# A change to a kernel

A Trainium2 kernel in raw Bass. Each change is traced through the code before it is run; then its result is given, and at the end why.

## The inputs

From the reference program:

~~~python
D_MODEL = 1024
BATCH = 1
SEQ = 256
DEPTH = 2
GRID_W = 64
HEAD_DIM = 64
ROPE_THETA = 10000.0
PLE_DIM = 256
NORM_EPS = 1e-6
NEG_INF = -1e30
Q_BLOCK = 128
A_HEADS = 4
A_Q_RANK = 256
A_KV_RANK = 128
A_NOPE = 64
A_ROPE = 32
A_V = 64
B_HEADS = 4
B_KV_HEADS = 2
C_PATTERNS = ((128, 1), (512, 4), (2048, 16))
C_HEADS_PER_GROUP = 4
C_BLOCK = 64
D_HEADS = 4
D_KV_HEADS = 2
D_HALF_WINDOW = 128
D_BLOCK = 128
N_BRANCHES = 4
BRANCH_WIDTH = 256
A_COLS = A_Q_RANK + A_KV_RANK + A_ROPE
B_COLS = (B_HEADS + 2 * B_KV_HEADS) * HEAD_DIM
C_COLS = len(C_PATTERNS) * 3 * C_HEADS_PER_GROUP * HEAD_DIM
D_COLS = (D_HEADS + 2 * D_KV_HEADS) * HEAD_DIM
GATE_COLS = N_BRANCHES * D_MODEL
IN_COLS = A_COLS + B_COLS + C_COLS + D_COLS + GATE_COLS
SPLIT_POINTS = (A_COLS, A_COLS + B_COLS, A_COLS + B_COLS + C_COLS, A_COLS + B_COLS + C_COLS + D_COLS)
D_FF = 4096
N_EXPERTS = 8
TOP_K = 2
MOE_FF = 3584
MOE_BLOCK = 128
N_DENSE = (DEPTH + 1) // 2
N_MOE = DEPTH // 2
def setup_inputs(seed: int = 0) -> dict:
    key = jax.random.key(seed)
    ks = iter(jax.random.split(key, 32))
    f32 = jnp.float32
    def w(shape, fan_in):
        return jax.random.normal(next(ks), shape, f32) * (fan_in ** -0.5)
    def gain(shape):
        return 1.0 + 0.05 * jax.random.normal(next(ks), shape, f32)
    return {
        "x": jax.random.normal(next(ks), (BATCH, SEQ, D_MODEL), f32),
        "p": jax.random.normal(next(ks), (DEPTH, BATCH, SEQ, PLE_DIM), f32),
        "w_in": w((DEPTH, D_MODEL, IN_COLS), D_MODEL),
        "a_qa_g": gain((DEPTH, A_Q_RANK)),
        "a_kva_g": gain((DEPTH, A_KV_RANK)),
        "a_w_uq": w((DEPTH, A_Q_RANK, A_HEADS * (A_NOPE + A_ROPE)), A_Q_RANK),
        "a_w_ukv": w((DEPTH, A_KV_RANK, A_HEADS * (A_NOPE + A_V)), A_KV_RANK),
        "b_q_g": gain((DEPTH, HEAD_DIM)),
        "b_k_g": gain((DEPTH, HEAD_DIM)),
        "d_sink": 0.5 * jax.random.normal(next(ks), (DEPTH, D_HEADS), f32),
        "w_branch": w((DEPTH, N_BRANCHES, BRANCH_WIDTH, D_MODEL), BRANCH_WIDTH),
        "w_out": w((DEPTH, D_MODEL, D_MODEL), D_MODEL),
        "mix_pre_g": gain((DEPTH, D_MODEL)),
        "mix_post_g": gain((DEPTH, D_MODEL)),
        "ffn_pre_g": gain((DEPTH, D_MODEL)),
        "ffn_post_g": gain((DEPTH, D_MODEL)),
        "ffn_w_gate": w((N_DENSE, D_MODEL, D_FF), D_MODEL),
        "ffn_w_up": w((N_DENSE, D_MODEL, D_FF), D_MODEL),
        "ffn_w_down": w((N_DENSE, D_FF, D_MODEL), D_FF),
        "router_w": w((N_MOE, D_MODEL, N_EXPERTS), D_MODEL),
        "router_b": 0.01 * jax.random.normal(next(ks), (N_MOE, N_EXPERTS), f32),
        "moe_w_gate": w((N_MOE, N_EXPERTS, D_MODEL, MOE_FF), D_MODEL),
        "moe_w_up": w((N_MOE, N_EXPERTS, D_MODEL, MOE_FF), D_MODEL),
        "moe_w_down": w((N_MOE, N_EXPERTS, MOE_FF, D_MODEL), MOE_FF),
        "ple_w_proj": w((DEPTH, PLE_DIM, D_MODEL), PLE_DIM),
        "ple_w_gate": w((DEPTH, D_MODEL, D_MODEL), D_MODEL),
        "ple_post_g": gain((DEPTH, D_MODEL)),
    }
def setup_inputs(seed=0):
    import zlib
    import numpy as np
    out = dict(_drawn_inputs(seed))
    spreads = {}
    factors = {'d_sink': 3.395, 'router_b': 8.0}
    for name, (base, spread) in spreads.items():
        noise = np.random.default_rng([zlib.crc32(name.encode()), seed]).standard_normal(out[name].shape)
        drawn = base * np.exp(spread * noise) if base else spread * noise
        out[name] = __import__('jax').numpy.asarray(drawn.astype(out[name].dtype))
    for name, factor in factors.items():
        out[name] = (out[name] * factor).astype(out[name].dtype)
    return out
~~~

## The kernel

This version passes the check below. Parts that the changes do not touch are left out, as marked.

~~~python
from contextlib import ExitStack
import numpy as np
import concourse.bass as bass
from concourse import mybir
ALU = mybir.AluOpType
ACT = mybir.ActivationFunctionType
AX = mybir.AxisListType
F32 = mybir.dt.float32
F32R = mybir.dt.float32r
I32 = mybir.dt.int32
P = 128
D_MODEL, SEQ, DEPTH = 1024, 256, 2
NT = SEQ // P
NK = D_MODEL // P
# ... lines 15 to 29 left out
RING = 6
SLOT = 2048
WORK = 26432
# ... lines 33 to 62 left out
        half = dim // 2
# ... lines 64 to 74 left out
WIDE_Z = [(B0, 512), (A0, B0 - A0), (D0, 512), (C0, 512)]
NARROW_Z = [(c, 256) for c in range(C0 + 512, D0, 256)]
def mixer_steps():
    zn = [("z", s) for s in NARROW_Z]
    steps = [("z", WIDE_Z[0]), ("norm_b",)] + [("z", s) for s in WIDE_Z[1:3]] + [("square_a",), ("z", WIDE_Z[3])]
# ... lines 80 to 120 left out
GROUPS = UNITS // GROUP
# ... lines 122 to 127 left out
def pv_places():
    after = {}
    for n, s in enumerate(MIXER):
# ... lines 131 to 133 left out
        after[n] = n
        if follows[0] in ("swap", "more", "score"):
# ... lines 136 to 154 left out
def statistics():
# ... lines 156 to 162 left out
    return {k: n for n, k in enumerate(order)}
STAT = statistics()
def exchange_uses():
# ... lines 166 to 171 left out
    for layer in range(DEPTH):
# ... lines 173 to 192 left out
        if layer % 2:
            for t in range(NT):
# ... lines 195 to 197 left out
                if t == 0:
                    add(layer, "proj", 0, 0)
                    add(layer, "proj", 0, 1)
            add(layer, "rank")
        else:
            for t, half in ((0, 0), (0, 1), (1, 0), (1, 1)):
                add(layer, "proj", t, half)
    return {u: n for n, u in enumerate(uses)}, beside_units
def exchange_banks():
    last, bank_of, prior = {0: None, 1: None, 2: None}, [], []
    before_units = {}
    for (layer, *name), n in USE.items():
# ... lines 210 to 212 left out
        bank = UP if name == ["proj", 1, 1] else min(allowed, key=lambda b: -1 if last[b] is None else last[b])
# ... lines 214 to 220 left out
UP = 2
# ... lines 222 to 224 left out
class Count:
    def __init__(self, sem, at=0):
        self.sem, self.at = sem, at
    def up(self, ins):
        ins.then_inc(self.sem, 1)
        self.at = self.at + 1
# ... lines 231 to 234 left out
def last_x_count(which, t, half):
    if which == 1:
        return X_COUNT(DEPTH - 1, 1, 0) + 2 * t + half
    return X_COUNT(DEPTH - 1, 1, 0) + 2 * NT + (t and 1 + half)
HALF_SQUARES = {(0, "ple", 1): 0, (DEPTH - 1, "fpost", 0): 1, (DEPTH - 1, "ple", 1): 2}
HALVES = [slice(0, 512), slice(512, 1024)]
def PARAMS(layer):
    return 16 * (11 * (layer + 1) + 3)
def wait_from(eng, sem, value):
    if not isinstance(value, int) or value > 0:
        eng.wait_ge(sem, value)
# ... lines 246 to 251 stand in the diff
        self.down_done, self.first_tile_done = sem("ff_down_done"), sem("ff_down_first_tile_done")
class ExpertPass:
    def __init__(self, sem, tag, slots, loads0):
        self.slots, self.loads0 = slots, loads0
        self.first_row = 0 if tag == "moe" else N_EXPERTS
        self.up_gate_hi, self.up_gate_split = sem(f"{tag}_up_gate_hi_ready"), sem(f"{tag}_up_gate_split")
        self.up_gate_used = sem(f"{tag}_up_gate_used")
        self.down_hi, self.down_split = sem(f"{tag}_down_hi_ready"), sem(f"{tag}_down_split")
        self.silu_ready = sem(f"{tag}_silu_ready")
        self.hidden_ready, self.turned = sem(f"{tag}_hidden_ready"), sem(f"{tag}_hidden_turned")
        self.turned_hi, self.turned_split = sem(f"{tag}_turned_hi_ready"), sem(f"{tag}_turned_split")
        self.down_done = sem(f"{tag}_down_done")
# ... lines 264 to 278 left out
def ring_plan():
    plan, at, loops = {}, 0, {}
    for layer in range(DEPTH):
        for s in MIXER:
# ... lines 283 to 286 left out
            if s[0] == "fill" and s[1] % 8 == 0:
                b = BRANCH_ID[BRANCH_ORDER[s[1] // 8]]
                for i in range(4):
                    plan[at] = (layer, "gate", b, i)
# ... lines 291 to 305 left out
FF_BLOCKS = 2 * CW // P
# ... lines 307 to 310 left out
def trunk(nc, args):
# ... lines 312 to 316 left out
    with ctx:
# ... lines 318 to 325 left out
        def sem(name):
            return ctx.enter_context(nc.semaphore(name))
# ... lines 328 to 333 left out
        hT = sb("hT", [P, NK, SEQ])
        work_at = place[0]
        work = sb("work", [P, WORK])
        def rounded(name, at, shape):
            return nc.alloc_sbuf_tensor_at(name, shape, F32R, offset=work_at + 4 * at)
# ... lines 339 to 346 left out
        rtr_w = sb("rtr_w", [P, NK, 8])
# ... lines 348 to 364 left out
        def carve(start=0):
            at = [start]
            def take(n):
                at[0] += n
                assert at[0] <= WORK
                return work[:, at[0] - n:at[0]]
# ... lines 371 to 379 left out
        take(NK * SEQ)
        oT = take(NK * SEQ)
        post_tmp = oT.rearrange("p (t d) -> p t d", t=NT)
        oT = oT.rearrange("p (b s) -> p b s", b=NK)
# ... lines 384 to 392 left out
        zT_hi = nc.alloc_sbuf_tensor_at("zT_hi", [P, NK, SEQ], F32R, offset=hT_at)
        zT_lo = rounded("zT_lo", 13376, [P, NK, SEQ])
        z_hi_w = rounded("z_hi_w", 15424, [P, 2, SLOT])
        on_qa, on_heads, on_kc = [rounded(f"narrow_hi{at}", at, [P, NK, CW]) for at in (7488, 16448, 19520)]
        NARROW_HI = [on_qa, on_kc, on_heads, on_kc, on_heads, on_kc, on_heads]
        gate_hi_low = rounded("gate_hi_low", 12096, [P, 2, 512])[:, :, :]
        gate_hi_b = rounded("gate_hi_b", 0, [P, NT, GATE0])[:, :, B0:C0]
        late_gate_hi = rounded("late_gate_hi", 1024, [P, 3, 2, 512])
        up_gate_hi_w = rounded("up_gate_hi_w", 0, [P, 4, SLOT])
        ple_tmp = work[:, 2048:4096].rearrange("p (t d) -> p t d", t=NT)
        weight_hi_w = rounded("weight_hi_w", 5120, [P, 4, SLOT])
        junk = work[:, 4096:4096 + D_MODEL]
        down_hi_w = rounded("down_hi_w", 8192, [P, 2, SLOT])
        down_lo_w = rounded("down_lo_w", 12288, [P, 2, SLOT])
        hidden_hi = rounded("hidden_hi", 16384, [P, 4, SEQ])
        hidden_lo = rounded("hidden_lo", 17408, [P, 4, SEQ])
        first_gate_lo = nc.alloc_sbuf_tensor_at("first_gate_lo", [P, SLOT], F32R, offset=cn_at + 4 * CONST_AT["mask"])
        take = carve(18432)
        hidden = take(2 * SEQ)
        silu = take(4 * SEQ)
        e_hidden, e_silu = hidden[:, 0:ECW], silu[:, 0:ECW]
        hidden = hidden.rearrange("p (n s) -> p n s", n=2)
        silu = silu.rearrange("p (n s) -> p n s", n=4)
# ... lines 416 to 421 stand in the diff
        back_sb = work[:, 13312:17408].rearrange("p (t n d) -> p t n d", t=NT, n=2)
        take = carve(25088)
        p_sb = take(NT * PLE_DIM).rearrange("p (t c) -> p t c", t=NT)
        pleT = take(2 * SEQ).rearrange("p (k s) -> p k s", k=2)
        halved = hT[:, :, :].rearrange("p k s -> p (k s)").rearrange("p (t d) -> p t d", t=NT)
        halved_1 = work[:, 25088:26112]
        first_part = p_sb.rearrange("p t c -> p (t c)")
        second_part = work[:, 19456:19968]
        ple_hi_0 = rounded("ple_hi_0", 0, [P, SLOT])
        fsum, second_rows = xn, work[:, 23040:25088].rearrange("p (t d) -> p t d", t=NT)
        last_y_hi, last_y_lo = rounded("last_y_hi", 25088, [P, D_MODEL]), rounded("last_y_lo", 22016, [P, D_MODEL])
        last_spread = rounded("last_spread", 18432 + 6 * SEQ, [P, SEQ])
        proj_w = work[:, 13376:15424].rearrange("p (k c) -> p k c", k=2)
# ... lines 435 to 438 left out
        first = take(NT * 8).rearrange("p (t e) -> p t e", t=NT)
# ... lines 440 to 451 left out
        ps = ctx.enter_context(nc.psum_tensor("ps", [P, 8, 512], F32))
        O_BANK = ps[:, 3, 0:SEQ].rearrange("p (h s) -> p h s", h=2)
        def acc(t):
            return ps[:, 4 + 2 * t:6 + 2 * t, :]
        GATE_BANK, TURN_BANK, UP_BANK, SPREAD_BANK = (ps[:, b, :] for b in range(4))
        BACK = [ps[:, 2:4, :], ps[:, 6:8, :]]
        GATHER = [ps[:, 6, :], ps[:, 7, :]]
# ... lines 459 to 485 left out
        half_ple_done, half_gate, half_prod, half_rows = [sem(f"second_tile_first_half_{n}") for n in ("ple", "gate", "product", "rows")]
# ... lines 487 to 506 left out
        ffn = FeedForward(sem)
# ... lines 508 to 513 left out
        def expert_lo(run, b, j):
            if run is main_pass and isinstance(b, int) and (b, j) == (0, 0):
# ... lines 516 to 519 left out
        def turn_banks(layer, kind, t):
            return ps[:, 0:2, :] if (layer, kind, t) == (DEPTH - 1, "xt", 0) else acc(t)
        def product_parts(parts, weights):
            return list(enumerate(((parts[0], weights[0]), (parts[0], weights[1]), (parts[1], weights[0]))))
# ... lines 524 to 533 left out
        def stream_slot(layer, n):
# ... lines 535 to 537 left out
            return WHERE[(layer, "gate", BRANCH_ID[BRANCH_ORDER[order]], c // 2)], c % 2
# ... lines 539 to 567 left out
        def _(sp):
            w_in_v = [w_in[l].rearrange("(k p) c -> p k c", p=P) for l in range(DEPTH)]
            def load(pos, after_over=False):
# ... lines 571 to 594 left out
                if prior >= 0:
# ... lines 596 to 601 left out
                    elif kind == "ple":
                        n = r[0]
                        if n == 2:
                            sp.wait_ge(ffn.down_split, 2 * FF_BODIES - 1)
                        else:
                            sp.wait_ge(ffn.gu_ready, N_FFN_BLOCKS - (2 if n < 2 else 0))
# ... lines 608 to 613 left out
            def loop_ended(run):
                if run is ffn:
                    sp.wait_ge(ffn.gu_ready, N_FFN_BLOCKS)
                    sp.wait_ge(ffn.down_split, 2 * FF_BODIES)
# ... lines 618 to 620 left out
            def ffn_loads(body):
                for i in range(2):
                    for j in range(3):
# ... lines 624 to 628 left out
                        elif j < 2:
                            sp.wait_ge(ffn.gu_ready, (body - 1) * FF_BLOCKS + 2 * (i + 1))
                        else:
                            sp.wait_ge(ffn.down_split, (body - 1) * 2 + i + 1)
# ... lines 633 to 688 left out
            for layer in range(DEPTH):
# ... lines 690 to 703 left out
                else:
                    all_expert_loads(main_pass)
                    sp.wait_ge(overflow_ready, 1)
                    more = sp.value_load(overflow[0:1, 0:1], min_val=0, max_val=1)
# ... lines 708 to 722 left out
        def _(pool):
# ... lines 724 to 778 left out
            for layer in range(DEPTH):
# ... lines 780 to 809 left out
                if layer % 2:
# ... lines 811 to 824 left out
                    more = pool.value_load(overflow[0:1, 0:1], min_val=0, max_val=1)
# ... lines 826 to 841 left out
        def _(pe):
            mm = nc.tensor.matmul
# ... lines 844 to 848 left out
            def emptied(layer, *name):
                pe.wait_ge(ex_done, USE[(layer,) + name] + 1)
# ... lines 851 to 857 left out
            def wide_product(layer, bank, i, half, t):
# ... lines 859 to 861 left out
                hi, lo = [a.rearrange("p (k c) -> p k c", k=4) for a in (z_hi_w[:, half, :], ring_lo[:, pos % RING, :])]
# ... lines 863 to 882 left out
            def split_product(layer, kind, i, t, halves=range(2)):
                pos = WHERE[(layer, kind, i)]
                pe.wait_ge(weight_split, weight_number(layer, kind, i) + 1)
                hi, lo = [w.rearrange("p (k c) -> p k c", k=2) for w in (weight_place(layer, kind, i), ring_lo[:, pos % RING, :])]
                for k in range(2):
                    for n, (a, w) in enumerate(((hT_hi, hi), (hT_hi, lo), (hT_lo, hi))):
                        for half in halves:
                            m = mm(acc(t)[:, half, :], a[:, 2 * i + k, t * P:(t + 1) * P], w[:, k, half * 512:(half + 1) * 512],
                                   start=(i == k == n == 0), stop=(i == 3 and k == 1 and n == 2))
                return m
            def gate_part(layer, u, t):
# ... lines 894 to 896 left out
                hi, lo = gate_hi(u), stream_lo(layer, len(NARROW_Z) + u)
                for k in range(2):
                    for n, (a, w) in product_parts((zT_hi, zT_lo), (hi, lo)):
                        m = mm(ps[:, 6 + t, :], a[:, 2 * kp + k, t * P:(t + 1) * P], w[:, k, :],
                               start=(kp == k == n == 0), stop=(kp == GROUP - 1 and k == 1 and n == 2))
                return m
            def up_part(layer, group, t):
# ... lines 904 to 914 left out
                bank = ps[:, 3 if last else UP, :]
                for k in range(2):
                    m = mm(bank, oT[:, 2 * branch + k, t * P:(t + 1) * P], wb[:, k, blk * 512:(blk + 1) * 512],
# ... lines 918 to 926 left out
            def swap(layer, item):
# ... lines 928 to 943 left out
                for u, g in enumerate(groups):
                    bank = bank_for(layer, "swap", item, u)
                    for i, b in enumerate(g):
# ... lines 947 to 961 left out
            def score(layer, j, b, h, g):
                n = SETS * layer + SET0[j] + g
                wait_from(pe, score_read, n)
                for i in range(1 + g):
                    for t in range(NT):
                        q, k = score_operands(b, h, g + i, t)
                        to = ps[:, 4 + t, i * P:(i + 1) * P] if g else ps[:, 4 + t, 0:SEQ]
                        m = mm(to, q, k, start=True, stop=True)
# ... lines 970 to 976 left out
            def head_values(layer, j, b, h):
                if h % 2 == 0:
                    pair = (len(JOBS) * layer + j) // 2
                    wait_from(pe, o_done, pair)
                for g in range(NSETS[b]):
                    emptied(layer, "turn", j, g)
                    n = SETS * layer + SET0[j] + g
                    for i in range(2):
                        for t in range(NT):
                            v = values(b, h, 0, i) if g == 0 else values(b, h, 1 + i, t)
                            m = mm(O_BANK[t * HD:(t + 1) * HD, h % 2, :], v, pT[:, n % NPT, i, t * P:(t + 1) * P],
                                   start=(g == i == 0), stop=(g == NSETS[b] - 1 and i == 1))
                    m.then_inc(pv_done, 1)
# ... lines 990 to 1006 stand in the diff
                    if j in (0, 2):
                        pe.wait_ge(ffn.down_split, 2 * body + j // 2 + 1)
                    jj = j % 4
                    down_product(acc, tiles, jj, first, last).then_inc(done, 1)
                if more == "end":
                    gate_up(0)
                    down(-1)
                    for j in range(FF_BLOCKS - 1):
                        gate_up(j + 1)
                        down(j, tiles=(0,), done=ffn.first_tile_done)
                    down(FF_BLOCKS - 1, tiles=(0,), done=ffn.first_tile_done, last=True)
# ... lines 1018 to 1024 left out
                if more is not None:
                    down(-1)
                gate_up(1)
                down(0, first=more is None)
# ... lines 1029 to 1032 left out
            def down_product(to, tiles, j, first, last):
                hi, lo = [w[:, j // 2, :].rearrange("p (k c) -> p k c", k=2) for w in (down_hi_w, down_lo_w)]
                for t in tiles:
                    for n, (a, w) in enumerate(((hidden_hi, hi), (hidden_hi, lo), (hidden_lo, hi))):
                        for half in range(2):
                            m = mm(to(t)[:, half, :], a[:, j, t * P:(t + 1) * P],
                                   w[:, j % 2, half * 512:(half + 1) * 512], start=first and n == 0, stop=last and n == 2)
                return m
            def turn_tokens(run, e):
                pe.wait_ge(run.rows_in, 16 * (e if run is main_pass else e + 1))
# ... lines 1043 to 1047 left out
            def gather_first(run):
                pe.wait_ge(first_picked, 1)
                pe.wait_ge(xn_done, 2 * NT * DEPTH)
                for half in range(2):
                    for i in range(4):
                        c = (4 * half + i) * P
                        for t in range(NT):
                            m = mm(GATHER[half][:, i * P:(i + 1) * P], xn[:, t, c:c + P], pick[:, t, :],
                                   start=(t == 0), stop=(t == NT - 1))
                    m.then_inc(run.gathered, 1)
            def expert_turn(run, b):
                pe.wait_ge(run.hidden_ready, b + 1)
# ... lines 1060 to 1063 left out
            def expert_down(run, b, first=False, last=False):
                pe.wait_ge(run.turned_split, b + 1)
                for j in range(E_BLOCKS):
# ... lines 1067 to 1069 left out
                    if j % 2:
                        m.then_inc(run.down_done, 1)
            def expert_chunk(run):
                def chunk(b, e, c):
                    no_chunk_before = isinstance(b, int) and b == 0
                    no_expert_before = isinstance(e, int)
                    def product(bank, j):
# ... lines 1077 to 1080 left out
                        hi = up_gate_hi_w[:, j, :].rearrange("p (k c) -> p k c", k=4)
                        lo = expert_lo(run, b, j).rearrange("p (k c) -> p k c", k=4)
                        for k in range(4):
                            for n, (xs, w) in enumerate(((tokens_hi, hi), (tokens_hi, lo), (tokens_lo, hi))):
                                m = mm(bank, xs[:, 4 * half + k, :], w[:, k, :], start=(half == k == n == 0),
                                       stop=(half == 1 and k == 3 and n == 2))
                        m.then_inc(run.up_gate_used, 1)
                    wait_from(pe, run.silu_ready, b)
# ... lines 1089 to 1101 left out
                    wait_from(pe, run.hidden_ready, b)
# ... lines 1103 to 1105 left out
            def experts(run):
                if run is main_pass:
# ... lines 1108 to 1111 left out
            def last_down(run):
                last = ALL_CHUNKS - 1
                expert_turn(run, last)
                if run is main_pass:
# ... lines 1116 to 1118 left out
            def down_by_halves(run, b):
                pe.wait_ge(run.turned_split, b + 1)
                for half in range(2):
                    for j in range(E_BLOCKS):
                        if half == 0 and j % 2 == 0:
                            pe.wait_ge(run.down_split, 2 * b + j // 2 + 1)
                        hi, lo = [w[:, j // 2, :].rearrange("p (k c) -> p k c", k=2) for w in (down_hi_w, down_lo_w)]
# ... lines 1126 to 1128 left out
                    m.then_inc(run.down_done, 1)
# ... lines 1130 to 1187 left out
            for layer in range(DEPTH):
                if layer == 0:
                    turn_split_tile(layer, "pre", xn, 0)
                for step_number, s in enumerate(MIXER):
                    if s[0] == "z":
                        c, w = s[1]
                        if s[1] in WIDE_Z:
                            i = WIDE_Z.index(s[1])
                            banks = [bank_for(layer, "z", c, t) for t in range(NT)]
                            if i == 0:
# ... lines 1198 to 1202 left out
                                wide_product(layer, banks[0], i, 1, 0).then_inc(ex_ready, 1)
# ... lines 1204 to 1214 left out
                        else:
# ... lines 1216 to 1218 left out
                            hi, lo = NARROW_HI[n], stream_lo(layer, n)
# ... lines 1220 to 1228 left out
                    elif s[0] == "project_a":
                        emptied(layer, "swap", "An", 1)
                        pe.wait_ge(params_in, PARAMS(layer))
                        for t in range(NT):
# ... lines 1233 to 1237 left out
                            mm(bank, lowT[:, 2, t * P:(t + 1) * P], w_ukv[:, :], start=True, stop=True).then_inc(ex_ready, 1)
# ... lines 1239 to 1330 left out
                else:
# ... lines 1332 to 1337 left out
                    mm(bank[:, 16:24], ones, chosen[:, 1, :], start=False, stop=True).then_inc(ex_ready, 1)
                    experts(main_pass)
                    pe.wait_ge(overflow_ready, 1)
                    more = pe.value_load(overflow[0:1, 0:1], min_val=0, max_val=1)
# ... lines 1342 to 1357 left out
        def _(act):
            copy, activation = nc.scalar.copy, nc.scalar.activation
            def taken(layer, *name):
                n = USE[(layer,) + name]
                act.wait_ge(ex_ready, n + 1)
                return ps[:, BANK_OF[n], :]
# ... lines 1364 to 1371 left out
            def turned_tile(layer, kind, t):
                for b in range(2):
                    bank = taken(layer, kind, t, b).rearrange("p (i s) -> p i s", i=4)
                    copy(hT[:, 4 * b:4 * b + 4, t * P:(t + 1) * P], bank).then_inc(ex_done, 1)
            def tile_his(layer, kind, t):
                to = zT_hi if kind == "pre" else hT_hi
                for b in range(2):
                    act.wait_ge(tile_turned, tile_number(layer, kind, t, b) + 1)
                    copy(to[:, 4 * b:4 * b + 4, t * P:(t + 1) * P], turn_banks(layer, kind, t)[:, b, :].rearrange("p (i s) -> p i s", i=4))\
# ... lines 1381 to 1386 left out
            def merged_his(layer, blk, t):
                bank = taken(layer, "merged", blk, t).rearrange("p (i s) -> p i s", i=4)
                activation(hT_hi[:, 4 * blk:4 * blk + 4, t * P:(t + 1) * P], bank, ACT.Copy, scale=0.5).then_inc(merged_hi, 1)
            def gate_tanh(layer, group, t):
# ... lines 1391 to 1397 left out
                activation(egate[:, t, :], ps[:, 6 + t, :], ACT.Tanh, scale=half_rstd[:, layer, t:t + 1]).then_inc(egate_done, 1)
# ... lines 1399 to 1402 left out
            def z_his(layer, i, half):
# ... lines 1404 to 1411 left out
                copy(wide(z_hi_w[:, half, :]), wide(slot_of(pos))).then_inc(z_hi, 1)
            def stream_his(layer, n):
# ... lines 1414 to 1427 left out
                if u < 0:
                    copy(NARROW_HI[n][:, :, :], stream_full(layer, n)).then_inc(stream_hi, 1)
                else:
                    copy(gate_hi(u), stream_full(layer, n)).then_inc(stream_hi, 1)
            def weight_his(layer, kind, i):
                pos = WHERE[(layer, kind, i)]
                loaded(act, pos)
                copy(weight_place(layer, kind, i), slot_of(pos)).then_inc(weight_hi, 1)
            def swapped(layer, item):
                if item in ("Aq", "Ak"):
                    for u in range(2):
                        bank = taken(layer, "swap", item, u)
                        dst = qaT if item == "Aq" else kaT
                        copy(dst[0:A_QK, 2 * u:2 * u + 2, :], bank[0:A_QK, :].rearrange("p (h s) -> p h s", h=2)).then_inc(ex_done, 1)
                elif item == "An":
                    for u, (a, n) in enumerate(((0, 2), (2, 1))):
                        bank = taken(layer, "swap", item, u)
                        copy(lowT[:, a:a + n, :], bank[:, 0:n * SEQ].rearrange("p (h s) -> p h s", h=n)).then_inc(ex_done, 1)
                elif item[-1] == "q":
                    to = qT if item[0] in "BD" else qcT[:, 2 * int(item[1]):2 * int(item[1]) + 2, :]
                    bank = taken(layer, "swap", item, 0)
                    copy(to[:, :, :], bank.rearrange("p (h s) -> p h s", h=2)).then_inc(ex_done, 1)
                else:
# ... lines 1451 to 1454 left out
                    ins = copy(to[:, a:a + n, :], keys)
                    if a == 0:
                        for half in range(2):
                            r, other = slice(half * HD, (half + 1) * HD), slice((1 - half) * HD, (2 - half) * HD)
                            ins = copy(to[r, n:2 * n, :], keys[other])
                    ins.then_inc(ex_done, 1)
            def up_gate_his(i, body):
                for n in range(2):
                    j = 3 * i + n
                    act.wait_ge(slot_in[ring_slot(j)], ((LOOPS[0] + j) // RING + 1 + body) * 16)
                    copy(up_gate_hi_w[:, 2 * i + n, :], ring[:, ring_slot(j), :]).then_inc(ffn.up_gate_hi, 1)
            def silus(body, last=False):
                block0 = body * FF_BLOCKS
                for j in range(FF_BLOCKS):
                    if j % 2 == 0:
                        n = 3 * (j // 2) + 2
# ... lines 1471 to 1479 stand in the diff
                        up_gate_his(0, body + 1)
            def expert_his(run, b, j):
                slot = expert_slot(j)
                act.wait_ge(run.slots[slot], (run.loads0[j] + 1 + b) * 16)
                if run is main_pass and isinstance(b, int) and (b, j) == (1, 0):
                    act.wait_ge(run.up_gate_used, 1)
                if j < 4:
                    copy(up_gate_hi_w[:, j, :], ring[:, slot, :]).then_inc(run.up_gate_hi, 1)
                else:
                    wait_from(act, run.down_done, 2 * (b - 1) + j - 3)
                    copy(down_hi_w[:, j - 4, :], ring[:, slot, :]).then_inc(run.down_hi, 1)
            def expert_silu(run, b):
                act.wait_ge(run.up_gate_used, 4 * b + 2)
                wait_from(act, run.hidden_ready, b)
                activation(e_silu, GATE_BANK, ACT.Silu).then_inc(run.silu_ready, 1)
            def turned_his(run, b):
                act.wait_ge(run.turned, b + 1)
                copy(hidden_hi[:, :, 0:CAP], TURN_BANK.rearrange("p (j n) -> p j n", j=E_BLOCKS)).then_inc(run.turned_hi, 1)
            def tokens(run, b, e, half, first):
# ... lines 1499 to 1501 left out
                copy(tokens_hi[:, 4 * half:4 * half + 4, :], GATHER[half].rearrange("p (k n) -> p k n", k=4)).then_inc(run.tokens_hi, 1)
            def fetch_rows(run, e):
                act.dma_start(token_rows, by_expert[run.first_row + e]).then_inc(run.rows_in, 16)
            def keep_result(run, e):
                act.wait_ge(run.down_done, 2 * (e + 1) * E_CHUNKS)
                copy(y_sb, acc(0).rearrange("p b c -> p (b c)")).then_inc(run.y_ready, 1)
                act.wait_ge(run.y_ready, e + 1)
                act.dma_start(by_expert[run.first_row + e], y_sb).then_inc(run.y_stored, 16)
            def expert_chunk(run):
                def chunk(b, e, c):
                    no_chunk_before = isinstance(b, int) and b == 0
                    no_expert_before = isinstance(e, int)
                    split_before = no_chunk_before and run is main_pass
# ... lines 1515 to 1521 left out
                    if c == 2:
                        if no_expert_before and run is main_pass:
# ... lines 1524 to 1528 left out
                    down_split_before = run is main_pass and isinstance(b, int) and b == 1
# ... lines 1530 to 1553 left out
            def last_result_his(half):
                act.wait_ge(main_pass.down_done, 2 * ALL_CHUNKS - 1 + half)
                copy(last_y_hi[:, half * 512:(half + 1) * 512], acc(0)[:, half, :]).then_inc(last_hi, 1)
# ... lines 1557 to 1598 left out
            def plain_turned(layer):
                copy(pleT, taken(layer, "pt").rearrange("p (k s) -> p k s", k=2)).then_inc(ex_done, 1)
            def plain_part(layer, to, t, half):
                activation(to[:, t, half * 512:(half + 1) * 512], taken(layer, "proj", t, half), ACT.Copy, scale=0.5)                    .then_inc(ex_done, 1)
            for layer in range(DEPTH):
# ... lines 1604 to 1612 left out
                for s in MIXER:
# ... lines 1614 to 1637 left out
                    elif s[0] == "project_a":
                        for t in range(NT):
# ... lines 1640 to 1642 left out
                            copy(qa_sb[:, t, :], bank[:, 0:384]).then_inc(ex_done, 1)
                            bank = taken(layer, "kva", t)
                            copy(kva[:, t, :], bank).then_inc(ex_done, 1)
# ... lines 1646 to 1656 left out
                    elif s[0] == "turn":
                        _, j, b, h = s
                        for g in range(NSETS[b]):
# ... lines 1660 to 1662 left out
                            copy(pT[:, n % NPT, :, :], bank.rearrange("p (k s) -> p k s", k=NT)).then_inc(ex_done, 1)
# ... lines 1664 to 1702 left out
                for t in range(NT):
# ... lines 1704 to 1710 left out
                    if t == 1 and layer % 2:
                        logits_out()
                        activation(first_part, taken(layer, "proj", 0, 0), ACT.Copy, scale=0.5).then_inc(ex_done, 1)
# ... lines 1714 to 1718 left out
                if layer % 2:
                    activation(second_part, taken(layer, "proj", 0, 1), ACT.Copy, scale=0.5).then_inc(ex_done, 1)
                turned_input(layer, 1)
                if layer % 2 == 0:
# ... lines 1723 to 1728 left out
                    act.wait_ge(ffn.first_tile_done, FF_BLOCKS)
# ... lines 1730 to 1732 left out
                    act.wait_ge(ffn.down_done, N_FFN_BLOCKS)
                    square((layer, "fpost", 1), acc(1).rearrange("p b c -> p (b c)"), junk)
                    copy(halved_1, halved[:, 1, :]).then_inc(second_half_moved, 1)
                else:
# ... lines 1737 to 1741 left out
                    copy(rank, bank[:, 0:24].rearrange("p (t e) -> p t e", t=3)).then_inc(ex_done, 1)
                    expert_his(main_pass, 0, 3)
                    act.wait_ge(ex_done, USE[(1, "proj", 0, 1)] + 1)
# ... lines 1745 to 1750 left out
                    more = act.value_load(overflow[0:1, 0:1], min_val=0, max_val=1)
                    with act.If(more <= 0):
# ... lines 1753 to 1756 left out
                        copy(last_spread[:, :], SPREAD_BANK[:, 0:SEQ]).then_inc(last_spread_ready, 1)
# ... lines 1758 to 1770 left out
                    with act.Else():
# ... lines 1772 to 1777 left out
                        copy(last_spread[:, :], SPREAD_BANK[:, 0:SEQ]).then_inc(last_spread_ready, 1)
# ... lines 1779 to 1800 left out
        def _(dve):
# ... lines 1802 to 1839 left out
            def tile_los(layer, kind, t):
                hi, lo = (zT_hi, zT_lo) if kind == "pre" else (hT_hi, hT_lo)
# ... lines 1842 to 1859 left out
            def gate_block(layer, group, t):
# ... lines 1861 to 1867 left out
                up = ps[:, 3 if group == GROUPS - 1 and t == 1 else UP, :]
# ... lines 1869 to 1887 left out
            def rotate(src, dst, table, t, heads, groups):
# ... lines 1889 to 1900 left out
                if dst is None:
# ... lines 1902 to 1968 left out
            def softmax(layer, j, b, h):
# ... lines 1970 to 1974 left out
                for g in range(NSETS[b]):
                    k = SETS * layer + SET0[j] + g
                    dve.wait_ge(scored, k + 1)
                    for t in range(NT):
                        s = ps[:, 4 + t, 0:SEQ]
# ... lines 1980 to 1986 left out
                    if b == "C" and g == 0 and odd_unit_before(j, b) is not None:
# ... lines 1988 to 1998 left out
                if b != "C" and odd_unit_before(j, b) is not None:
# ... lines 2000 to 2008 left out
            def up_gate_los(i, body):
                for n in range(2):
                    slot = ring_slot(3 * i + n)
                    dve.wait_ge(ffn.up_gate_hi, 4 * body + 2 * i + n + 1)
                    v.tensor_tensor(ring_lo[:, slot, :], ring[:, slot, :], up_gate_hi_w[:, 2 * i + n, :], ALU.subtract)\
                        .then_inc(ffn.up_gate_split, 1)
            def hiddens(body, last=False):
                block0 = body * FF_BLOCKS
                for j in range(FF_BLOCKS):
                    if j % 2 == 0:
                        dve.wait_ge(ffn.down_hi, body * 2 + j // 2 + 1)
                        wait_from(dve, ffn.down_done, block0 + j - 2)
# ... lines 2021 to 2034 stand in the diff
                    if j == 2 and not last:
                        up_gate_los(0, body + 1)
            def expert_los(run, b, j):
                slot = expert_slot(j)
                if j < 4:
                    dve.wait_ge(run.up_gate_hi, 4 * b + j + 1)
                    v.tensor_tensor(expert_lo(run, b, j), ring[:, slot, :], up_gate_hi_w[:, j, :], ALU.subtract)\
                        .then_inc(run.up_gate_split, 1)
                else:
                    dve.wait_ge(run.down_hi, 2 * b + j - 3)
                    wait_from(dve, run.down_done, 2 * (b - 1) + j - 3)
                    v.tensor_tensor(down_lo_w[:, j - 4, :], ring[:, slot, :], down_hi_w[:, j - 4, :], ALU.subtract)\
                        .then_inc(run.down_split, 1)
            def expert_hidden(run, b):
                dve.wait_ge(run.silu_ready, b + 1)
                dve.wait_ge(run.up_gate_used, 4 * b + 4)
                wait_from(dve, run.turned, b)
                v.tensor_tensor(e_hidden, e_silu, UP_BANK, ALU.mult).then_inc(run.hidden_ready, 1)
            def turned_los(run, b):
                dve.wait_ge(run.turned_hi, b + 1)
                v.tensor_tensor(hidden_lo[:, :, 0:CAP], TURN_BANK.rearrange("p (j n) -> p j n", j=E_BLOCKS),
                                hidden_hi[:, :, 0:CAP], ALU.subtract).then_inc(run.turned_split, 1)
# ... lines 2057 to 2065 left out
            def find_rows():
# ... lines 2067 to 2069 left out
                for n, onehot in enumerate((first, second)):
# ... lines 2071 to 2073 left out
            def last_pick():
# ... lines 2075 to 2080 left out
                for n, onehot in enumerate((first, second)):
# ... lines 2082 to 2118 left out
            def ple_ends(layer):
# ... lines 2120 to 2143 left out
                for part in HALVES:
                    ins = v.scalar_tensor_tensor(out=x[:, 1, part], in0=ple_tmp[:, 1, part], scalar=rstd[:, k:k + 1], in1=x[:, 1, part],
# ... lines 2146 to 2254 left out
            for layer in range(DEPTH):
# ... lines 2256 to 2264 left out
                for s in MIXER:
# ... lines 2266 to 2286 left out
                    elif s[0] == "norm_a":
                        r = stage(layer, "An")
                        for t in range(NT):
                            for kind, a, w in (("low_q", 0, A_Q_RANK), ("low_kv", A_Q_RANK, A_KV_RANK)):
                                k = STAT[(layer, kind, t)]
                                dve.wait_ge(rstd_done, STAT[(layer, "low_kv", NT - 1)] + 1)
                                ins = v.scalar_tensor_tensor(out=r[:, t, a:a + w], in0=z[:, t, a:a + w], scalar=rstd[:, k:k + 1],
# ... lines 2294 to 2321 left out
                for t in range(NT):
                    dve.wait_ge(mix_done, NT * layer + t + 1)
                    if t == 1 and layer % 2 == 0:
                        n = USE[(layer, "pt")]
                        dve.wait_ge(ex_ready, n + 1)
                        v.tensor_copy(pleT, ps[:, BANK_OF[n], :].rearrange("p (k s) -> p k s", k=2)).then_inc(ex_done, 1)
                    residual(layer, "post", 1, t, flat(t), post_tmp[:, t, :])
                    if t == 1 and layer % 2 == 0:
# ... lines 2330 to 2332 left out
                        v.tensor_scalar(halved[:, 0, 0:512], ps[:, BANK_OF[n], :], 0.5, None, ALU.mult).then_inc(ex_done, 1)
# ... lines 2334 to 2337 left out
                if layer % 2 == 0:
                    tile_los(layer, "fpre", 1)
                    dve.wait_ge(ex_ready, USE[(layer, "proj", 1, 1)] + 1)
# ... lines 2341 to 2345 left out
                    dve.wait_ge(ffn.first_tile_done, FF_BLOCKS)
# ... lines 2347 to 2349 left out
                    dve.wait_ge(ffn.down_done, N_FFN_BLOCKS)
                    residual(layer, "fpost", 3, 1, flat(1), post_tmp[:, 1, :])
                else:
# ... lines 2353 to 2356 left out
                    more = dve.value_load(overflow[0:1, 0:1], min_val=0, max_val=1)
                    steps = step.at
# ... lines 2359 to 2378 left out
                    with dve.Else():
# ... lines 2380 to 2390 left out
                        for t in range(NT):
                            dve.wait_ge(over_back[t], 32)
                            for n in range(2):
                                ins = v.scalar_tensor_tensor(out=fsum[:, t, :], in0=back_sb[:, t, n, :], scalar=far_weight[:, n, t:t + 1],
# ... lines 2395 to 2434 left out
~~~

## The check

Each version is built for the chip and then run in the instruction-level simulator with its race detector on. The run must end, and the outputs must be finite and agree with the reference within bounds. A version can fail by a data race, a semaphore race, a deadlock, NaN or inf, wrong values, a read of memory that it has not written, or a refusal by the build. The simulator fills memory that was never written with NaN and refuses most reads of bytes that still belong to an earlier tile. The race detector takes semaphore waits and drains, with what follows from them, as order. Queue order serves between TensorE's matmuls and transposes, except in the row-tile case below; on another engine it does not order a compute instruction's write after an earlier compute instruction's read, whatever the distance. It also counts as data races, when nothing orders them, two engines on one PSUM bank and 32-partition quadrant, reads included; two matmuls from different row tiles of one tiling mode into one bank and quadrant; and two Pool instructions in which different Q7 cores both read or both write the same 16 partitions, the cores being counted from each operand's start partition. A wait on an engine's compute instruction covers its earlier compute instructions. Most reads of SBUF or PSUM bytes last written under another tensor's name are refused, padding included.

## Change 1, to the kernel above

~~~diff
--- before.py
+++ after.py
@@ -246,6 +246,7 @@
 class FeedForward:
     def __init__(self, sem):
         self.gu_ready, self.silu_ready = sem("ff_gate_up_ready"), sem("ff_silu_ready")
+        self.gate_summed = sem("ff_gate_halves_summed")
         self.hidden_step, self.hidden_ready = sem("ff_hidden_step"), sem("ff_hidden_ready")
         self.up_gate_hi, self.up_gate_split = sem("ff_up_gate_hi_ready"), sem("ff_up_gate_split")
         self.down_hi, self.down_split = sem("ff_down_hi_ready"), sem("ff_down_split")
@@ -416,6 +417,7 @@
         small_at = 18432 + 7 * SEQ
         hT_hi = rounded("hT_hi", 20992, [P, NK, SEQ])
         hT_lo = rounded("hT_lo", 23040, [P, NK, SEQ])
+        hT_both = rounded("hT_both", 20992, [P, 2, NK, SEQ])
         tokens_hi = rounded("tokens_hi", 20992, [P, NK, CAP])
         tokens_lo = rounded("tokens_lo", 22016, [P, NK, CAP])
         y_sb, token_rows = work[:, 23040:24064], work[:, 24064:25088]
@@ -990,17 +992,20 @@
             def feed_forward(body, more=None):
                 block0 = body * FF_BLOCKS
                 def gate_up(j):
-                    wait_from(pe, ffn.hidden_ready, block0 + j - 3)
+                    wait_from(pe, ffn.hidden_ready, block0 + j - 1)
                     if j % 2 == 0:
                         pe.wait_ge(ffn.up_gate_split, body * 4 + j + 2)
                     cols = slice((j % 2) * P, (j % 2 + 1) * P)
                     for i in range(2):
                         hi = up_gate_hi_w[:, 2 * (j // 2) + i, :].rearrange("p (k c) -> p k c", k=NK)
                         lo = ring_lo[:, ring_slot(3 * (j // 2) + i), :].rearrange("p (k c) -> p k c", k=NK)
+                        both = ps[:, 2 * (j % 2) + i, :].rearrange("p (n s) -> p n s", n=2)
                         for k in range(NK):
-                            for n, (w, xs) in enumerate(((hi, hT_hi), (hi, hT_lo), (lo, hT_hi))):
-                                m = mm(ps[:, j, i * SEQ:(i + 1) * SEQ], w[:, k, cols], xs[:, k, :],
-                                       start=(k == 0 and n == 0), stop=(k == NK - 1 and n == 2))
+                            if k == NK - 1:
+                                mm(both[:, 0, :], lo[:, k, cols], hT_hi[:, k, :], start=False, stop=False)
+                            m = mm(both, hi[:, k, cols], hT_both[:, :, k, :], start=(k == 0), stop=(k == NK - 1))
+                            if k < NK - 1:
+                                mm(both[:, 0, :], lo[:, k, cols], hT_hi[:, k, :], start=False, stop=False)
                     m.then_inc(ffn.gu_ready, 1)
                 def down(j, first=False, last=False, tiles=range(NT), done=ffn.down_done):
                     pe.wait_ge(ffn.hidden_ready, block0 + j + 1)
@@ -1471,9 +1476,8 @@
                         act.wait_ge(slot_in[ring_slot(n)], ((LOOPS[0] + n) // RING + 1 + body) * 16)
                         wait_from(act, ffn.down_done, block0 + j - 2)
                         copy(down_hi_w[:, j // 2, :], ring[:, ring_slot(n), :]).then_inc(ffn.down_hi, 1)
-                    act.wait_ge(ffn.gu_ready, block0 + j + 1)
-                    wait_from(act, ffn.hidden_ready, block0 + j - 3)
-                    activation(silu[:, j, :], ps[:, j, SEQ:2 * SEQ], ACT.Silu).then_inc(ffn.silu_ready, 1)
+                    act.wait_ge(ffn.gate_summed, block0 + j + 1)
+                    activation(silu[:, j, :], silu[:, j, :], ACT.Silu).then_inc(ffn.silu_ready, 1)
                     if j == 0:
                         up_gate_his(1, body)
                     if j == 2 and not last:
@@ -2021,14 +2025,19 @@
                         v.tensor_tensor(down_lo_w[:, j // 2, :], ring[:, ring_slot(3 * (j // 2) + 2), :], down_hi_w[:, j // 2, :],
                                         ALU.subtract).then_inc(ffn.down_split, 1)
                     h, hi, lo = hidden[:, j % 2, :], hidden_hi[:, j, :], hidden_lo[:, j, :]
+                    up, gate = ps[:, 2 * (j % 2), :], ps[:, 2 * (j % 2) + 1, :]
+                    dve.wait_ge(ffn.gu_ready, block0 + j + 1)
+                    wait_from(dve, ffn.hidden_ready, block0 + j)
+                    steps = block0 * 3 + 3 * j
+                    v.tensor_tensor(silu[:, j, :], gate[:, 0:SEQ], gate[:, SEQ:2 * SEQ], ALU.add).then_inc(ffn.gate_summed, 1)
+                    v.tensor_tensor(h, up[:, 0:SEQ], up[:, SEQ:2 * SEQ], ALU.add).then_inc(ffn.hidden_step, 1)
+                    wait_from(dve, ffn.down_done, block0 + j - 3)
                     dve.wait_ge(ffn.silu_ready, block0 + j + 1)
-                    wait_from(dve, ffn.down_done, block0 + j - 3)
-                    wait_from(dve, ffn.hidden_ready, block0 + j)
-                    v.tensor_tensor(h, silu[:, j, :], ps[:, j, 0:SEQ], ALU.mult).then_inc(ffn.hidden_step, 1)
-                    steps = block0 * 2 + 2 * j
                     dve.wait_ge(ffn.hidden_step, steps + 1)
+                    v.tensor_tensor(h, silu[:, j, :], h, ALU.mult).then_inc(ffn.hidden_step, 1)
+                    dve.wait_ge(ffn.hidden_step, steps + 2)
                     v.tensor_copy(hi, h).then_inc(ffn.hidden_step, 1)
-                    dve.wait_ge(ffn.hidden_step, steps + 2)
+                    dve.wait_ge(ffn.hidden_step, steps + 3)
                     v.tensor_tensor(lo, h, hi, ALU.subtract).then_inc(ffn.hidden_ready, 1)
                     if j == 0:
                         up_gate_los(1, body)
~~~

### Trace

1. The hunks, in order.
- `FeedForward` gains the semaphore `gate_summed`.
- A new name, `hT_both`, F32R [P, 2, NK, SEQ] at work column 20992.
- `gate_up`: the wait becomes `hidden_ready` j-1. The banks become `2 * (j % 2) + i`. The three 256-column products per k become one 512-column product from `hT_both` plus one 256-column product with `lo`.
- `silus`: the waits on `gu_ready` and `hidden_ready` go. ACT now waits on `gate_summed` and works in place on `silu[:, j, :]`.
- `hiddens`: DVE sums the gate halves into `silu` and the up halves into `h`. `hidden_step` now counts three per block.

2. Space and layout. 2*8*256 = 4096 words from 20992 end at 25088, inside `WORK` = 26432. Entry [0] covers `hT_hi` (20992 to 23040) and entry [1] covers `hT_lo` (23040 to 25088). `hT_both[:, :, k, :]` has steps 2048 and 1 inside one partition, with 512 moving elements, which is within the matmul limit. The geometry is exact.

3. Arithmetic. For k=0, `mm(both, hi, hT_both, start=True)` writes all 512 columns of the bank. The `lo` product then adds to columns 0 to 255, whose bits are set. For k=3 both products add. For k=7 the `lo` product comes first, then the wide one with stop. Columns 0 to 255 hold hi*x_hi + lo*x_hi and columns 256 to 511 hold hi*x_lo. Their sum is the old three-term total, and i=0 stays up while i=1 stays gate. The last wide instruction carries `gu_ready`.

4. PSUM reuse. Does `gate_up(2)` overwrite banks 0 and 1 while they are being read? It waits on `hidden_ready` >= block0+1, so block 0 is finished. `gate_up(3)` waits for block0+2 before banks 2 and 3 are written. In the next body, `gate_up(0)` waits for block0-1, which covers block 2 of the previous body, the last user of banks 0 and 1. `gate_up(1)` waits for block0, covering block 3. Block j is read by DVE while PE can write only the other pair. No bank conflict arises here.

5. Step counts. Block 0 has steps=0: the `h` sum makes 1, the product 2 and the copy 3. The waits are 1, 2 and 3. Block 2 has steps=6 and waits for 7, 8 and 9. In body 1 with four blocks, `block0 * 3` = 12, which is the number left by body 0. These agree.

6. Overwrites on DVE and ACT. The `silu` sum for (body 1, j) overwrites a value read by ACT and by the product of body 0. `wait_from(dve, ffn.hidden_ready, block0 + j)` stands before it, and that count follows the product, which had itself waited on `silu_ready`. `h` uses the slot of j-2, whose readers the same wait covers. `hidden_hi[:, j]` is rewritten only after `down_done` >= block0+j-3, as before.

7. ACT lost its direct wait on `gu_ready`. At j=2, `up_gate_his(0, body + 1)` overwrites weights used by `gate_up(0)` and `gate_up(1)`. ACT waits on `gate_summed` block0+3, posted after DVE waited on `gu_ready` block0+3, so the order is carried through DVE. The same chain serves `up_gate_his(1, body)` after j=0.

8. Could it deadlock? PE runs `gate_up(1)`, then `down(0)`, then `gate_up(2)`. DVE's first sum needs only `gu_ready` and the `down_hi` copy. ACT issues that copy before waiting on `gate_summed`. DVE then waits on `silu_ready`, which ACT posts after the sum. At j=2 both wait on `down_done` block0, from `down(0)`, which precedes `gate_up(2)` in PE's program. No cycle shows.

9. Operand legality of the sums. `gate` is `ps[:, 2 * (j % 2) + 1, :]`, and the instruction is `v.tensor_tensor(silu[:, j, :], gate[:, 0:SEQ], gate[:, SEQ:2 * SEQ], ALU.add)`. Both tensor inputs lie in PSUM, and the `up` sum has the same form. The Trainium skill's PSUM page allows a VectorE instruction at most one tensor input from PSUM, and says a second is read as zeros with no error reported. The hi*x_lo term would be lost on the chip. Whether the builder enforces this rule cannot be read from the lines.

10. Who writes the bytes of `hT_both`? `tile_his` copies to `hT_hi`, chosen by `to = zT_hi if kind == "pre" else hT_hi`. `tile_los` uses the pair `(hT_hi, hT_lo)`. No printed hunk redirects either to `hT_both`, and the name occurs only at its allocation and as the moving operand in `gate_up`.

11. Does the separate allocation amount to a mere view? `rounded` calls `nc.alloc_sbuf_tensor_at(name, ...)`, so `hT_both` is another tensor with its own name at the same address. The check refuses most reads of bytes last written under another tensor's name. At layer 0, body 0, j=0, i=0, k=0, the wide matmul reads k row 0 of both halves, last written as `hT_hi` and `hT_lo`. The neighbouring `lo` product reads `hT_hi` under its own name and is fine. The old code read each half under its writer's name.

12. Could a later write under `hT_both` rescue it? None exists in the changed lines, and the omitted parts are unchanged and cannot use a name that was new in this diff. The read is reached on every schedule, because `gate_up(0)` is the first product of the feed-forward body.

13. Ranking. Synchronisation, bank reuse and the sum algebra hold. Two faults stand. The foreign-name read in the first wide product is certain and precedes any DVE sum in time. The two-PSUM-input sum comes later in the run, unless the builder refuses that operand pair beforehand, which would turn the result into a refusal. The forecast is a refused read of bytes belonging to another tensor at the first `gate_up`.

Verdict before the run: it reads memory that it has not written, or goes out of bounds (chance of passing: 5 in 100).

### Result

The version was refused by the build.

~~~text
AssertionError: tensor_tensor: in0 and in1 cannot both be in PSUM; an instruction reads at most one non-scalar input from PSUM (copy one to SBUF first)
  line 2441, in kernel: trunk(nc, args)
  line 1804, in trunk: @block.vector
  line 2350, in _: hiddens(0)
  line 2032, in hiddens: v.tensor_tensor(silu[:, j, :], gate[:, 0:SEQ], gate[:, SEQ:2 * SEQ], ALU.add).then_inc(ffn.gate_summed, 1)
~~~

## Trying a fix

Step 9 found it: in `hiddens`, `in0` is `gate[:, 0:SEQ]` and `in1` is `gate[:, SEQ:2 * SEQ]`, both PSUM. The `up` sum repeats it. SBUF copies repair both. Steps 10 to 12's foreign names and bank 2's earlier reuse after `proj` (1, 1) also need mending.

~~~diff
--- before.py
+++ after.py
@@ -416,7 +416,6 @@
         silu = silu.rearrange("p (n s) -> p n s", n=4)
         small_at = 18432 + 7 * SEQ
-        hT_hi = rounded("hT_hi", 20992, [P, NK, SEQ])
-        hT_lo = rounded("hT_lo", 23040, [P, NK, SEQ])
         hT_both = rounded("hT_both", 20992, [P, 2, NK, SEQ])
+        hT_hi, hT_lo = hT_both[:, 0, :, :], hT_both[:, 1, :, :]
         tokens_hi = rounded("tokens_hi", 20992, [P, NK, CAP])
         tokens_lo = rounded("tokens_lo", 22016, [P, NK, CAP])
@@ -993,4 +992,6 @@
                 block0 = body * FF_BLOCKS
                 def gate_up(j):
+                    if more is None:
+                        emptied(0, "proj", 1, 1)
                     wait_from(pe, ffn.hidden_ready, block0 + j - 1)
                     if j % 2 == 0:
@@ -2029,14 +2030,17 @@
                     dve.wait_ge(ffn.gu_ready, block0 + j + 1)
                     wait_from(dve, ffn.hidden_ready, block0 + j)
-                    steps = block0 * 3 + 3 * j
-                    v.tensor_tensor(silu[:, j, :], gate[:, 0:SEQ], gate[:, SEQ:2 * SEQ], ALU.add).then_inc(ffn.gate_summed, 1)
-                    v.tensor_tensor(h, up[:, 0:SEQ], up[:, SEQ:2 * SEQ], ALU.add).then_inc(ffn.hidden_step, 1)
+                    steps = block0 * 5 + 5 * j
+                    v.tensor_copy(silu[:, j, :], gate[:, 0:SEQ]).then_inc(ffn.hidden_step, 1)
+                    v.tensor_copy(h, up[:, 0:SEQ]).then_inc(ffn.hidden_step, 1)
+                    dve.wait_ge(ffn.hidden_step, steps + 2)
+                    v.tensor_tensor(silu[:, j, :], silu[:, j, :], gate[:, SEQ:2 * SEQ], ALU.add).then_inc(ffn.gate_summed, 1)
+                    v.tensor_tensor(h, h, up[:, SEQ:2 * SEQ], ALU.add).then_inc(ffn.hidden_step, 1)
                     wait_from(dve, ffn.down_done, block0 + j - 3)
                     dve.wait_ge(ffn.silu_ready, block0 + j + 1)
-                    dve.wait_ge(ffn.hidden_step, steps + 1)
+                    dve.wait_ge(ffn.hidden_step, steps + 3)
                     v.tensor_tensor(h, silu[:, j, :], h, ALU.mult).then_inc(ffn.hidden_step, 1)
-                    dve.wait_ge(ffn.hidden_step, steps + 2)
+                    dve.wait_ge(ffn.hidden_step, steps + 4)
                     v.tensor_copy(hi, h).then_inc(ffn.hidden_step, 1)
-                    dve.wait_ge(ffn.hidden_step, steps + 3)
+                    dve.wait_ge(ffn.hidden_step, steps + 5)
                     v.tensor_tensor(lo, h, hi, ALU.subtract).then_inc(ffn.hidden_ready, 1)
                     if j == 0:
~~~

Each sum now has one PSUM input, and `hidden_step` counts five per block: two copies, the `h` sum, the product and the `hi` copy. Views of `hT_both` give its writers and readers one name. The added `emptied` wait keeps the first `gate_up` calls off bank 2 until `proj` (1, 1) is drained; likely ACT drains it before `silus`. The main risks are an unseen use of `hT_hi` as a handle and ordering in left-out lines. Chance of passing: 77 in 100.

The patched version passed the check.

The run bears out the copies, which cure the fault: each sum has one PSUM input, and the wide product stays. It was not run on a chip. DVE gains two copies per block. Neither the `hT_both` views nor the `emptied` wait was tested alone, so "also need mending" is unproven; the latter rests on left-out lines. `gate_up(0)` does not write bank 2 yet also waits. The printed `plain_part` in the scalar block supports the guess that ACT drains `proj` (1, 1): it takes the `proj` bank and increments `ex_done`; in layer 0 DVE also waits for `ex_ready` of `USE[(layer, "proj", 1, 1)] + 1`.

## Why change 1 failed

The deciding rule is that a VectorE instruction takes at most one tensor input from PSUM. The Trainium skill's PSUM page states it for the chip, and the builder asserts it while the program is being formed, before any simulated instruction. Before the change the only PSUM input of the product was `ps[:, j, 0:SEQ]`, beside `silu` in SBUF.

On a chip. The build refuses this version, so no program exists and nothing reaches a chip.

The trace in hindsight. Step 9 found the pair and the rule, then left enforcement open. Step 13 ranked it below the name fault by run time, although it allowed that the builder might refuse first. The check's list names a refusal by the build, and each version is built before it is run, so such a refusal precedes every simulated read.

The name fault of steps 10 to 12 was never reached by a run. The patched version lacks it, since `hT_hi` and `hT_lo` are views of `hT_both` and share its one tensor name.

Step 4 cleared bank reuse only within the feed-forward. In body 0 `gate_up(1)` waits for `hidden_ready` 0, so not at all, and writes bank 2, where `exchange_banks` puts `["proj", 1, 1]` (`UP = 2`). The patched version adds `emptied(0, "proj", 1, 1)` before the products of the first body. No run showed that likely race.

Step 8 erred too: at j=2, `down_done` >= block0 asks for the downs of the earlier bodies' blocks, the last of them issued as `down(-1)`. It does not ask for `down(0)`, and in body 0 it asks for nothing.

To carry over. When a change splits a matmul result into parts that VectorE must add, check the memory of both tensor inputs of each new VectorE instruction, and rank a breach of an operand rule that the builder may enforce ahead of any fault that needs the program to run. When blocks move to other PSUM banks, check also who used those banks before the loop began.
